# A change to a kernel

A Trainium2 kernel in Tile. Each change is traced through the code before it is run; then its result is given, and at the end why.

## The inputs

From the reference program:

~~~python
D_MODEL = 1024
BATCH = 1
SEQ = 1024
DEPTH = 1
MEM_LEN = 256
N_BRANCH = 4
BRANCH_WIDTH = D_MODEL // 4
RW_HEADS = 4
RW_HEAD_DIM = BRANCH_WIDTH // RW_HEADS
RW_DECAY_RANK = 64
RW_AAA_RANK = 64
RW_GATE_RANK = 160
RW_LN_EPS = 64e-5
RW_SHIFT_COLS = 3 * BRANCH_WIDTH + RW_DECAY_RANK + RW_AAA_RANK + RW_GATE_RANK
CONV_CH = BRANCH_WIDTH
CONV_WIDTH = 31
GLA_HEADS = 4
GLA_DK = BRANCH_WIDTH // 2 // GLA_HEADS
GLA_DV = BRANCH_WIDTH // GLA_HEADS
GLA_GATE_RANK = 16
GLA_TAU = 16.0
GLA_CHUNK = 64
GLA_EPS = 1e-5
FOX_HEADS = 4
FOX_HEAD_DIM = BRANCH_WIDTH // FOX_HEADS
FOX_BLOCK = 128
XA_HEADS = 4
XA_HEAD_DIM = D_MODEL // XA_HEADS
D_FF = ((8 * D_MODEL + 3 * 256 - 1) // (3 * 256)) * 256
ALPHA = (2.0 * DEPTH) ** 0.25
BETA = (8.0 * DEPTH) ** -0.25
LN_EPS = 1e-5
D_IN = sum(COL_SIZES)
kernel_name = "hybrid_rwkv7_conv_gla_fox_deepnorm"
_first_inputs = setup_inputs
_narrow_inputs = setup_inputs
~~~

The reference program's inputs, by name, type and shape:

~~~text
x: float32 [1, 1024, 1024]
mem: float32 [1, 256, 1024]
w_in: float32 [1, 1024, 7220]
rw_mu: float32 [1, 1056]
rw_w0: float32 [1, 256]
rw_w2: float32 [1, 64, 256]
rw_a0: float32 [1, 256]
rw_a2: float32 [1, 64, 256]
rw_g2: float32 [1, 160, 256]
rw_kk: float32 [1, 256]
rw_ka: float32 [1, 256]
rw_rk: float32 [1, 4, 64]
rw_ln_g: float32 [1, 256]
rw_ln_b: float32 [1, 256]
rw_up: float32 [1, 256, 1024]
cv_w: float32 [1, 31, 256]
cv_b: float32 [1, 256]
cv_ln_g: float32 [1, 256]
cv_ln_b: float32 [1, 256]
cv_up: float32 [1, 256, 1024]
gla_a2: float32 [1, 16, 128]
gla_ab: float32 [1, 128]
gla_ln_g: float32 [1, 256]
gla_up: float32 [1, 256, 1024]
fox_bf: float32 [1, 4]
fox_up: float32 [1, 256, 1024]
gate_b: float32 [1, 4, 1024]
w_out: float32 [1, 1024, 1024]
xa_wq: float32 [1, 1024, 1024]
xa_wk: float32 [1, 1024, 1024]
xa_wv: float32 [1, 1024, 1024]
xa_wo: float32 [1, 1024, 1024]
ffn_w1: float32 [1, 1024, 2816]
ffn_w3: float32 [1, 1024, 2816]
ffn_w2: float32 [1, 2816, 1024]
ln_g: float32 [1, 3, 1024]
ln_b: float32 [1, 3, 1024]
~~~

## The kernel

This version passes the check below. Parts that the changes do not touch are left out, as marked.

~~~python
import itertools
import math
from contextlib import ExitStack
import numpy as np
import concourse.bass as bass
import concourse.tile as tile
from concourse import mybir
from concourse._compat import with_exitstack
F32 = mybir.dt.float32
F32R = mybir.dt.float32r
BF16 = mybir.dt.bfloat16
U32 = mybir.dt.uint32
# ... lines 13 to 17 left out
DRAM = bass.MemoryType.DRAM
P = 128
T = 1024
D = 1024
KD = D // P
TH = 512
MEM = 256
NFF = 2816 // P
ALPHA = 2.0 ** 0.25
# ... lines 27 to 50 left out
def _consts():
# ... lines 52 to 54 left out
    def put(name, a):
        c[:, CC[name]:CC[name] + a.shape[1]] = a
# ... lines 57 to 76 left out
def hybrid_kernel(ctx, tc, io, out):
    nc = tc.nc
    mm = nc.tensor.matmul
    tt = nc.vector.tensor_tensor
    stt = nc.vector.scalar_tensor_tensor
# ... lines 82 to 84 left out
    wp = ctx.enter_context(tc.tile_pool(name="wp", bufs=2))
    pA = ctx.enter_context(tc.tile_pool(name="pA", bufs=16))
    pB = ctx.enter_context(tc.tile_pool(name="pB", bufs=9))
    pM = ctx.enter_context(tc.tile_pool(name="pM", bufs=8))
    stg = ctx.enter_context(tc.tile_pool(name="stg", bufs=3))
    cq_stack = ExitStack()
    cq = cq_stack.enter_context(tc.tile_pool(name="cq", bufs=1))
    dp = ctx.enter_context(tc.tile_pool(name="dp", bufs=1, space=DRAM))
    psg = ctx.enter_context(tc.tile_pool(name="psg", bufs=2, space=PSUM))
    bank = [0]
    def gps(name, shape=(P, TH), both=True):
        bank[0] = 1 - bank[0] if both else 0
        return psg.tile(list(shape), F32, tag=("g", "g2")[bank[0]], name=name)
# ... lines 98 to 111 left out
    def pc(name, i=0):
        return par[:, PC[name] + i:PC[name] + i + 1]
    ident = C("ident")
    hcol = C("bones")[:, 0::64]
    def load_consts():
# ... lines 117 to 125 left out
        nc.sync.dma_start(lv, io["levels"])
# ... lines 127 to 129 left out
        nc.sync.dma_start(cf, io["consts"][:, CC["ce"]:])
        nc.scalar.copy(ce, cf)
    def split(hi, lo, src, eng=nc.vector):
        nc.scalar.copy(hi, src)
        eng.tensor_tensor(out=lo, in0=src, in1=hi.bitcast(F32), op=ALU.subtract)
    def weight(src, pool=wp, th="whi", tl="wlo", eng=nc.vector, rp=wp, tr="raw"):
        raw = rp.tile([P, D], F32, tag=tr, name="wraw")
        nc.sync.dma_start(raw, src)
        hi = pool.tile([P, D], F32R, tag=th, name="whi")
        lo = pool.tile([P, D], F32R, tag=tl, name="wlo")
        split(hi, lo, raw, eng)
        return hi, lo
    def mm3(ps, pairs, start=True, stop=True, lag=99):
        n = len(pairs)
        for i in range(n + min(lag, n)):
            if i < n:
                mm(ps, lhsT=pairs[i][0], rhs=pairs[i][2], start=start and i == 0, stop=False)
            if i >= min(lag, n):
                lh, ll, rh, rl = pairs[i - min(lag, n)]
                mm(ps, lhsT=ll, rhs=rh, start=False, stop=False)
                latest[0] = mm(ps, lhsT=lh, rhs=rl, start=False, stop=stop and i == n + min(lag, n) - 1)
        return latest[0]
    latest = [None]
    def queued():
        return tc.issue_after(latest[0].ins)
    def drain(gen, n=None):
        while n is None or n > 0:
# ... lines 157 to 162 stand in the diff
        res = []
        for g in gens:
            next(g)
        yield
        for g in gens:
            drain(collect(g, res))
        return res
    def weave(fill, streams, n=1, idle=0, gate=None):
        live = [[g, None] for g in streams]
        while live or idle > 0:
            if not live:
                idle -= 1
            drain(fill, n)
            left = []
            for g in live:
                if g[1] is None or gate() >= g[1]:
                    with queued():
                        g[1] = next(g[0], g)
                if g[1] is not g:
                    left.append(g)
            live = left
    def run(gen):
        while True:
            try:
                next(gen)
            except StopIteration as e:
                return e.value
    def rstd(srcs, col, alloc, op, const, minus=(), order=ExitStack):
# ... lines 191 to 193 left out
        with order():
# ... lines 195 to 207 left out
        tt(out=e, in0=r, in1=r, op=ALU.mult)
        tt(out=e, in0=e, in1=v, op=ALU.mult)
        tsc(out=e, in0=e, scalar1=-0.5, scalar2=1.5, op0=ALU.mult, op1=ALU.add)
        tt(out=r, in0=r, in1=e, op=ALU.mult)
# ... lines 212 to 220 left out
    def hs(hf):
        return slice(hf * TH, (hf + 1) * TH)
    warm = stg.tile([P, TH], F32, tag="stg", name="warm")
    nc.vector.memset(warm, 0.0)
    ps = gps("ps_warm")
    for _ in range(3):
        mm(ps, lhsT=warm[:, 0:P], rhs=warm, start=True, stop=True)
    w_first = weight(io["wblk"][0])
    nc.sync.dma_start(par, io["params"])
    xraw = [pM.tile([P, T], F32, tag="M", name="xraw") for _ in range(KD)]
    xh = [pA.tile([P, T], F32R, tag="A", name="xh") for _ in range(KD)]
    xl = [pA.tile([P, T], F32R, tag="A", name="xl") for _ in range(KD)]
    for hf in range(2):
# ... lines 234 to 238 left out
    def project(src, evac, w=None, pieces=1, both=True):
        wh, wl = w or weight(src)
        for hf in range(2):
# ... lines 242 to 250 left out
    rkv = {n: [pB.tile([P, 2, TH], F32, tag="B", name=f"{n}{hf}") for hf in range(2)] for n in "rkv"}
    lo_in = {n: pB.tile([P, T], F32, tag="B", name=n) for n in ("xwa", "xg", "misc")}
# ... lines 253 to 262 left out
        tt(out=d0[:, 1:TH], in0=raw[:, 0:TH - 1], in1=raw[:, 1:TH], op=ALU.subtract)
        tt(out=d1, in0=raw[:, TH - 1:T - 1], in1=raw[:, TH:T], op=ALU.subtract)
        stt(out=d0, in0=d0, scalar=pc("mu", bi), in1=raw[:, 0:TH], op0=ALU.mult, op1=ALU.add)
        stt(out=d1, in0=d1, scalar=pc("mu", bi), in1=raw[:, TH:T], op0=ALU.mult, op1=ALU.add)
# ... lines 267 to 271 left out
    HK = KD // 2
    class Sevens:
        def __init__(self, ring, maker):
            self.ring, self.maker, self.made, self.used = ring, maker(self), [], 0
        def piece(self, src):
            pool, tag = self.ring[len(self.made) % len(self.ring)]
            t = pool.tile([P, 2, TH], F32R, tag=tag, name="piece")
            split(t[:, 0], t[:, 1], src)
            return t
        def top_up(self, n=99):
            while n > 0 and len(self.made) - self.used < len(self.ring):
                t = next(self.maker, None)
                if t is None:
                    return
                self.made.append(t)
                n -= 1
        def product(self, rh, alloc):
            self.top_up()
            ps = alloc()
            w, (h, l) = self.made[self.used], rh
            mm3(ps, [(w[:, 0, k * P:(k + 1) * P], w[:, 1, k * P:(k + 1) * P], h[k], l[k]) for k in range(HK)])
            self.used += 1
            return ps
        def seven(self, rhs, alloc, term, done):
            u, v = term()
            nc.scalar.copy(u, self.product(rhs[0], alloc))
            done(0, 0, u, self.product(rhs[1], alloc))
            tt(out=u, in0=u, in1=self.product(rhs[2], alloc), op=ALU.add)
            tt(out=v, in0=u, in1=self.product(rhs[3], alloc), op=ALU.add)
            ps = self.product(rhs[4], alloc)
            tt(out=u, in0=u, in1=ps, op=ALU.add)
            done(1, 1, v, ps)
            done(1, 0, u, self.product(rhs[5], alloc))
            done(0, 1, v, self.product(rhs[6], alloc))
    def comb(a, b, op):
        t = stg.tile([P, TH], F32, tag="stg", name="wcomb")
        nc.gpsimd.tensor_tensor(out=t, in0=a, in1=b, op=op)
        return t
    def sums(raws):
        a11, a21, a22 = raws[0][:, 0:TH], raws[1][:, 0:TH], raws[1][:, TH:]
        s1 = comb(a21, a22, ALU.add)
        s2 = comb(s1, a11, ALU.subtract)
        return s1, s2, comb(a11, a21, ALU.subtract)
    def plain(bi, w=None, between=None):
        raw = pM.tile([P, T], F32, tag="M", name="praw")
        g = project(io["wblk"][bi], lambda hf, ps: nc.scalar.copy(raw[:, hs(hf)], ps), w)
        drain(g, 1)
        if between:
            between()
        drain(g)
        shift(bi, raw)
    with ExitStack() as es:
        xtp = es.enter_context(tc.tile_pool(name="xtp", bufs=12))
        pairs0 = list(range(4, 8, 2)) + list(range(9, 9 + len(ST_BLOCKS), 2))
        def rows(u):
            pool, tag = (pM, "M") if u % 2 else (wp, "raw")
            raws = []
            for i in range(2):
                raws.append(pool.tile([P, D], F32, tag=tag, name="wraw"))
                nc.sync.dma_start(raws[i], io["wblk"][pairs0[u] + i])
            return raws
        def making(sv):
            nxt, ss = rows(0), None
# ... lines 335 to 378 left out
            t = pM.tile([P, 2, TH], F32, tag="M", name="term")
# ... lines 380 to 383 left out
            raws = [pM.tile([P, T], F32, tag="M", name="praw") for _ in range(2)]
            def done(i, l, a, ps):
                tt(out=raws[i][:, hs(l)], in0=a, in1=ps, op=ALU.add)
# ... lines 387 to 391 left out
            def done(i, l, a, ps):
                n = BLOCKS[b + i]
                t = pM.tile([P, TH], F32, tag="M", name="stg2")
                tt(out=t, in0=a, in1=ps, op=ALU.add)
                if n[0] == "c":
                    if n[1] == "b":
                        act(t, t, AF.Sigmoid)
                    held.setdefault(l, []).append(t)
                    if len(held[l]) < 2:
                        return
                    tt(out=t, in0=t, in1=held[l][0], op=ALU.mult)
                    n = "cu" + n[2]
                elif n[:2] == "fq":
                    act(t, t, AF.Copy, scale=0.125)
                nc.sync.dma_start(st_d[n][:, hs(l)], t)
            sv.seven(rhs0, bank0, term, done)
        for k in range(HK):
            t = pM.tile([P, TH], F32, tag="M", name="x12")
# ... lines 410 to 412 left out
    def rwkv(t1, ps1, fill):
# ... lines 414 to 419 left out
        AT = [t1.tile([P, 4, P], F32, tag=f"AT{c}", name=f"AT{c}") for c in range(4)]
# ... lines 421 to 447 left out
        def prepare(hf):
# ... lines 449 to 454 left out
            a, kk, sq = (pM.tile([P, 2, TH], F32, tag="M", name=n) for n in ("a", "kk", "sq"))
# ... lines 456 to 486 left out
            G = pM.tile([P, 4, 256], F32, tag="M", name="G")
# ... lines 488 to 525 left out
            y = pM.tile([P, 2, TH], F32, tag="M", name="y")
# ... lines 527 to 669 left out
            sq = pM.tile([P, 2, TH], F32, tag="M", name="ysq")
# ... lines 671 to 691 left out
        res = []
# ... lines 693 to 697 left out
        drain(fill)
# ... lines 699 to 709 left out
        s2 = es.enter_context(tc.tile_pool(name="s2", bufs=4))
# ... lines 711 to 715 left out
        act(tmp, tmp, AF.Exp, scale=-1.0)
        act(tmp, tmp, AF.Ln, bias=1.0)
        stt(out=dst, in0=x, scalar=0.0, in1=tmp, op0=ALU.min, op1=ALU.subtract)
# ... lines 719 to 721 left out
        def load(n):
            t = pB.tile([P, T], F32, tag="B", name=n)
            nc.sync.dma_start(t, st_d[n])
            return t
        gz = pB.tile([P, T], F32, tag="B", name="gz")
# ... lines 727 to 731 left out
                t = pB.tile([P, 2, TH], F32, tag="B", name="gin")
# ... lines 733 to 736 left out
        first = inputs(0)
        la = pB.tile([P, 8, P], F32, tag="B", name="la")
# ... lines 739 to 746 left out
        ke = pB.tile([P, T], F32, tag="B", name="ke")
        o = [pB.tile([P, T], F32, tag="B", name=f"go{b}") for b in range(2)]
        scm = []
        for _ in range(2):
            t = pB.tile([P, 2, 4, P], F32, tag="B", name="scm")
# ... lines 752 to 756 left out
        for hf in range(2):
# ... lines 758 to 859 left out
        fz = pB.tile([4, T], F32, tag="B", name="fz")
        nc.sync.dma_start(fz, fz_d)
        tsc(out=fz, in0=fz, scalar1=par[0:4, PC["foxb"]:PC["foxb"] + 1], scalar2=None, op0=ALU.add)
        tmp = pB.tile([4, T], F32, tag="B", name="fztmp")
# ... lines 864 to 892 left out
                    t = t2.tile([66, T], F32, tag="T", name=n)
# ... lines 894 to 896 left out
                    th = pB.tile([66, T], F32R, tag="B", name=n + "h")
# ... lines 898 to 900 left out
            vt = pB.tile([P, T], F32, tag="B", name="fvt")
            nc.sync.dma_start(vt, st_d[f"fv{p}"])
            vr = pB.tile([P, 8, P], F32, tag="B", name="fvr")
# ... lines 904 to 935 left out
        pr = pB.tile([P, T], F32, tag="B", name="fp")
# ... lines 937 to 943 left out
        pt = pB.tile([P, 8, P], F32, tag="B", name="fpt")
# ... lines 945 to 968 left out
    def conv(ps2):
        ys = []
        for b in range(2):
            u = pB.tile([P, T], F32, tag="B", name="cu")
            nc.sync.dma_start(u, st_d[f"cu{b}"])
            y = pB.tile([P, T], F32, tag="B", name="cy")
# ... lines 975 to 981 left out
        for hf in range(2):
# ... lines 983 to 986 left out
            sq = []
# ... lines 988 to 1002 left out
    class HL:
        def __init__(self, pool, tag, name, n=KD):
            self.h, self.l = [], []
            for lst in (self.h, self.l):
                for _ in range(n // 2):
                    t = pool.tile([P, 2, TH], F32R, tag=tag, name=name)
                    lst += [t[:, 0], t[:, 1]]
# ... lines 1010 to 1021 left out
    def up_weights(br, j, t2):
        raw = t2.tile([P, 256], F32, tag="uraw", name="uraw")
# ... lines 1024 to 1031 left out
    def first_branch(t2):
        y = values(0, t2)
        for j in range(KD):
            u = up_weights(0, j, t2)
            gh, gl = weight(io["wblk"][len(BLOCKS) + j])
            merged.append(pM.tile([P, T], F32, tag="M", name="merged"))
# ... lines 1038 to 1050 left out
    def other_branches(t2):
        for br in (1, 2, 3):
# ... lines 1053 to 1056 left out
            def ahead(n):
                while len(sgs) < min(n, len(todo)):
                    j, hf = todo[len(sgs)]
                    late = 3 in ready
                    t = (pB if late else t2).tile([P, TH], F32, tag="B" if late else "sg", name="gsig",
                                                  bufs=9 if late else 3)
# ... lines 1063 to 1076 left out
    def merge(t2):
        yield from first_branch(t2)
        others = other_branches(t2)
        for j in range(KD):
            yield from gate_block(16 + j, stg, "stg")
            for _ in range(10 if 3 in ready else 4):
                if next(others, None) is None:
                    break
                yield
        while True:
            r = next(others, others)
            if r is others:
# ... lines 1089 to 1091 left out
    with ExitStack() as es:
        ty = es.enter_context(tc.tile_pool(name="ty", bufs=2))
        ps2 = es.enter_context(tc.tile_pool(name="ps2", bufs=2, space=PSUM))
# ... lines 1095 to 1099 left out
        with tc.tile_pool(name="t2", bufs=1) as t2:
            cv = conv(ps2)
            next(cv)
            weave(pieces, [gla(t2, ps2), cv])
        with tc.tile_pool(name="t3", bufs=4) as t3:
            c_d = []
            weave(pieces, [collect(fox_decay(t3, ps2), c_d)])
            weave(pieces, [fox(t3, ps2, c_d[0])], FOX_PIECES)
        drain(pieces)
    cq_stack.close()
    t4 = ctx.enter_context(tc.tile_pool(name="t4", bufs=12))
    ps4 = ctx.enter_context(tc.tile_pool(name="ps4", bufs=4, space=PSUM))
    def proj_pairs(wh, wl, hl):
        return [(wh[:, k * P:(k + 1) * P], wl[:, k * P:(k + 1) * P], hl.h[k], hl.l[k]) for k in range(KD)]
# ... lines 1114 to 1125 stand in the diff
                self.eng.tensor_tensor(out=self.s, in0=a, in1=self.ap[j], op=ALU.add)
        def square(self, j, c, first):
            ap = self.ap[j]
            tt(out=ap, in0=ap, in1=c, op=ALU.subtract)
            t = self.tmp()[:, 0:self.w]
            act(t, ap, AF.Square)
            if first:
                self.acc = t
# ... lines 1134 to 1140 stand in the diff
                act(dst, ap, AF.Identity, scale=g, bias=b)
            else:
                nc.gpsimd.tensor_scalar(out=dst, in0=ap, scalar1=g, scalar2=b, op0=ALU.mult, op1=ALU.add)
        def steps(self, sink):
            q = self.alloc("ps_mean")[:, 0:self.w]
            with queued():
                mm(q, lhsT=C("ones1k"), rhs=self.s, start=True, stop=True)
            yield
            for j in range(KD):
                self.square(j, q, j == 0)
                yield
# ... lines 1152 to 1158 stand in the diff
            w, H = self.w, KD // 4
            if j < H:
                super().add(j)
            if j == H - 1:
                self.c = self.alloc("ps_mean")[:, 0:w]
                mm(self.c, lhsT=C("ones256"), rhs=self.s, start=True, stop=True)
                for i in range(H):
                    self.square(i, self.c, i == 0)
# ... lines 1167 to 1173 stand in the diff
        def finish(self, dst):
            last, acc = KD - 1, self.acc
            t = cp.tile([P, 1], F32, tag="warm", name="warm")
            act(t, acc[:, 0:1], AF.Sqrt)
            self.square(last, self.c, True)
            ds = (self.s1, self.ap[last])
            m = self.alloc("ps_mean")[:, 0:self.w]
            for i, d in enumerate(ds):
                mm(m, lhsT=C("ones1k"), rhs=d, start=i == 0, stop=i == 1)
            def centre(js):
                for j in js:
                    tt(out=self.ap[j], in0=self.ap[j], in1=m, op=ALU.subtract)
            root = rstd((acc, self.acc), C("ones1k", 1), self.alloc, ALU.add, LN_EPS, minus=ds)
            centre(range(KD - 2))
            res = []
            root = collect(root, res)
            next(root)
            centre(range(KD - 2, KD))
# ... lines 1192 to 1201 stand in the diff
        stt(out=dst, in0=xr, scalar=ALPHA, in1=ps, op0=ALU.mult, op1=ALU.add)
    mh += [HL(pB, "B", "mA"), HL(t4, "T", "mB")]
    for hf in range(2):
        for j in range(KD):
            split(mh[hf].h[j], mh[hf].l[j], merged[j][:, hs(hf)])
    x1 = [pM.tile([P, T], F32, tag="M", name="x1") for _ in range(KD)]
    x1_d = dp.tile([KD, P, T], F32, tag="x1_d", name="x1_d")
    xq = [HL(pB, "B", "x1A"), HL(t4, "T", "x1B")]
    def sink1(hf):
        def f(j, ap):
            nc.sync.dma_start(x1_d[j, :, hs(hf)], ap)
            split(xq[hf].h[j], xq[hf].l[j], ap)
# ... lines 1214 to 1216 left out
    def memory():
        mth, mtl = [], []
        for g in range(2):
            raw = wp.tile([P, 4, MEM], F32, tag="raw", name="mraw")
            nc.sync.dma_start(raw, io["memT"][4 * g:4 * g + 4].rearrange("k p m -> p k m"))
            h = pA.tile([P, 4, MEM], F32R, tag="A", name="memh")
            l = pA.tile([P, 4, MEM], F32R, tag="A", name="meml")
            split(h, l, raw)
            mth += [h[:, k] for k in range(4)]
            mtl += [l[:, k] for k in range(4)]
        def load(n):
            h, g = units[n]
            kw = dict(pool=pA, th="A", tl="A", rp=t4, tr="T") if n > 6 and n % 2 else {}
            if g < 2:
                return weight(io["xa_wk"][2 * h + g], **kw)
            return weight(io["xa_wv"][2 * h + g - 2], eng=nc.vector if g == 2 else nc.gpsimd, **kw)
        units = [(h, g) for h in range(4) for g in range(4)]
        ws = [load(0)]
        for n, (h, g) in enumerate(units):
# ... lines 1236 to 1239 left out
                    th_, tl_ = (pA.tile([P, 4, MEM], F32R, tag="A", name=n_) for n_ in ("kTh", "kTl"))
# ... lines 1241 to 1246 left out
            else:
                if h == 0 and g == 2:
                    for lst, n_ in ((vhi, "vh"), (vlo, "vl")):
                        lst.extend(pA.tile([P, D], F32R, tag="A", name=n_) for _ in range(2))
                if g == 2:
                    ps = gps("ps_v", (P, 2, MEM))
                for m in range(2):
                    ms = slice(m * P, (m + 1) * P)
                    for i in range(4):
                        k, cs = 4 * (g - 2) + i, slice(i * MEM, (i + 1) * MEM)
# ... lines 1257 to 1260 left out
                if g == 3:
                    cs = slice(h * MEM, (h + 1) * MEM)
# ... lines 1263 to 1268 left out
    side, mem = iter(()), memory()
    for hf in range(2):
        ln = Norm(x1, hs(hf), 0, sps)
        for j in range(KD):
# ... lines 1273 to 1278 left out
            drain(side, 3)
            if hf == 1 and j >= 2:
                drain(mem, 1)
        drain(side)
        side = ln.steps(sink1(hf))
    for n in (2, 2, 2, 2, 1, 1, 2, 2, 2, 2):
        drain(mem, 1)
        drain(side, n)
    drain(side)
    qh = [HL(pA, "A", "qA"), HL(pM, "M", "qB")]
    probs = t4.tile([P, 2, MEM], F32, tag="xp", name="xp", bufs=1)
    def attend(hf, h):
        def scores(i):
            ps = sps("ps_xs", (P, MEM))
            ts_ = slice(i * P, (i + 1) * P)
# ... lines 1294 to 1311 left out
        pth = t4.tile([P, 2, TH], F32R, tag="T", name="pth")
        ptl = t4.tile([P, 2, TH], F32R, tag="T", name="ptl")
# ... lines 1314 to 1316 left out
        with tc.issue_after(ins):
            for d in range(2):
                ps = sps("ps_xo")
                cs = slice((2 * h + d) * P, (2 * h + d + 1) * P)
# ... lines 1321 to 1324 left out
        for ps, pairs, _ in items:
            yield mm3(ps, pairs[0:4], True, False)
        for ps, pairs, evac in items:
# ... lines 1328 to 1330 left out
    def queries():
# ... lines 1332 to 1337 left out
        ws = [weight(io["xa_wq"][j]) for j in (KD - 2, KD - 1)]
        for hf in range(2):
            yield from gemms([item(ws[0], KD - 2, hf)])
            yield from gemms([item(ws[1], KD - 1, hf)])
    x2 = [pB.tile([P, T], F32, tag="B", name="x2") for _ in range(KD)]
    ln2 = []
    def outputs(hf):
        ws = []
# ... lines 1346 to 1350 left out
        for js in ((0, 1), (2,), (3,), (4,), (5,), (6,), (7,)):
# ... lines 1352 to 1356 left out
        for _ in range(n):
# ... lines 1358 to 1383 left out
    def diff(a, b):
        t = stg.tile([P, TH], F32, tag="stg", name="xdiff")
        nc.gpsimd.tensor_tensor(out=t, in0=a, in1=b, op=ALU.subtract)
        return t
    def sink2(hf):
        def f(j, ap):
            split(xf[hf].h[j], xf[hf].l[j], ap)
        return f
    def sums_of_x():
        xt.extend((HL(pA, "A", "xT12"), HL(t4, "T", "xT3", KD // 2)))
        for k in range(KD // 2):
            j = k + KD // 2
            b11, b12, b22 = x2[k][:, hs(0)], x2[k][:, hs(1)], x2[j][:, hs(1)]
            t1 = diff(b12, b11)
            split(xt[0].h[k], xt[0].l[k], t1)
            yield
            t2 = diff(b22, t1)
            split(xt[0].h[j], xt[0].l[j], t2)
            yield
            t3 = diff(b22, b12)
            split(xt[1].h[k], xt[1].l[k], t3)
            yield
    def ffn_weights(f, eng=nc.vector, **kw):
        return [weight(io[n][f], eng=eng, **kw) for n in ("ffn_w1", "ffn_w3")]
    early = dict(pool=pA, th="A", tl="A", rp=t4, tr="T")
    w13 = []
    side = ln2[0].steps(sink2(0))
    og = outputs(1)
    for _ in range(8):
        fill(og, 2)
        drain(side, 3)
        if len(w13) == 0 and _ == 6:
# ... lines 1416 to 1426 stand in the diff
            p.append(gps("ps_lead"))
            mm3(p[-1], proj_pairs(*w, xf[hf]))
            drain(side, m)
# ... lines 1430 to 1438 stand in the diff
        pool, tag = place or RING[len(made) % len(RING)]
        t = pool.tile([P, 2, TH], F32R, tag=tag, name="piece")
# ... lines 1441 to 1497 stand in the diff
            t = next(maker, None)
            if t is None:
# ... lines 1500 to 1525 stand in the diff
        used[0] += 1
# ... lines 1527 to 1565 stand in the diff
        drain(lead_up(f, 0, w13[f], ((1, 4), (4, 1), (1, 4), (4, 0))[f]))
        if f == 0:
            w13.append(ffn_weights(2, nc.gpsimd))
        if f == 1:
            w13.append(ffn_weights(3, nc.gpsimd, pool=pM, th="M", tl="M"))
    drain(side)
    side = sums_of_x()
    for f in reversed(range(LEAD)):
        g = lead_up(f, 1, w13[f] if f > 1 else ffn_weights(f), (2, 2))
        if f == 0:
            top_up(1)
            next(g)
            top_up(2)
        drain(g)
    drain(side)
    xt4 = HL(pA, "A", "xT4", HK)
    for k in range(HK):
# ... lines 1583 to 1604 stand in the diff
            tt(out=ps, in0=a, in1=ps, op=ALU.add)
# ... lines 1606 to 1677 stand in the diff
    o = {}
    off = {}
    n = 0
    for name, size in (("r", 256), ("k", 256), ("v", 256), ("xw", 64), ("xa", 64), ("xg", 160),
                       ("ca", 256), ("cb", 256), ("gq", 128), ("gk", 128), ("gv", 256), ("gr", 256),
                       ("gz", 16), ("fq", 256), ("fk", 256), ("fv", 256), ("fz", 4), ("gate", 4096)):
# ... lines 1684 to 1687 left out
    z = lambda m: np.zeros((D, m), w.dtype)
    blocks = []
    for b in BLOCKS:
        if b == "xwa":
            blocks.append(cols("xw", 0, 128))
        elif b == "xg":
            blocks.append(cols("xg", 0, 128))
        elif b == "misc":
            blocks.append(np.concatenate([cols("xg", 128, 32), cols("gz", 0, 16), z(16),
                                          cols("fz", 0, 4), z(60)], 1))
        elif b in ("gq", "gk"):
            blocks.append(cols(b))
        else:
            blocks.append(cols(b[:-1], int(b[-1]) * P))
    blocks += [cols("gate", j * P) for j in range(32)]
    def tiles(m):
        K, F = m.shape
        return m.reshape(K // P, P, F // P, P).transpose(2, 1, 0, 3).reshape(F // P, P, K)
    o["wblk"] = tiles(np.concatenate(blocks, 1))
    o["xT"] = f["x"][0].T.reshape(KD, P, T)
    o["memT"] = f["mem"][0].T.reshape(KD, P, MEM)
    for n in ("w_out", "xa_wq", "xa_wk", "xa_wo", "ffn_w1", "ffn_w3"):
# ... lines 1710 to 1715 left out
    def put(name, a):
        a = a.reshape(-1, P).T
        prm[:, PC[name]:PC[name] + a.shape[1]] = a
# ... lines 1719 to 1735 left out
def _build(arrays):
    import concourse.bacc as bacc
    nc = bacc.Bacc("TRN2", target_bir_lowering=False, num_devices=1, dynamic_dma_scratch_size=2048)
    io = {n: nc.dram_tensor(n, a.shape, mybir.dt.from_np(a.dtype), kind="ExternalInput").ap()
# ... lines 1740 to 1751 left out
~~~

## The check

Each version is built for the chip and then run in the instruction-level simulator with its race detector on. The run must end, and the outputs must be finite and agree with the reference within bounds. A version can fail by a data race, a semaphore race, a deadlock, NaN or inf, wrong values, a read of memory that it has not written, or a refusal by the build. The simulator fills memory that was never written with NaN and refuses most reads of bytes that still belong to an earlier tile. Tile gives a tile its slot at its first write; tiles of one tag take their slots in the order in which the code first writes them, while other ready work may be reordered; a deadlock over slots is found when the kernel is built. The race detector takes semaphore waits and drains, with what follows from them, as order. Queue order serves between TensorE's matmuls and transposes, except in the row-tile case below; on another engine it does not order a compute instruction's write after an earlier compute instruction's read, whatever the distance. It also counts as data races, when nothing orders them, two engines on one PSUM bank and 32-partition quadrant, reads included; two matmuls from different row tiles of one tiling mode into one bank and quadrant; and two Pool instructions in which different Q7 cores both read or both write the same 16 partitions, the cores being counted from each operand's start partition. A wait on an engine's compute instruction covers its earlier compute instructions. Most reads of SBUF or PSUM bytes last written under another tensor's name are refused, padding included.

## Change 1, to the kernel above

~~~diff
--- before.py
+++ after.py
@@ -157,6 +157,10 @@
             if next(gen, gen) is gen:
                 return
             n = n if n is None else n - 1
+    def collect_all(gen, res):
+        for x in gen:
+            res.append(x)
+            yield
     def collect(gen, res):
         res.append((yield from gen))
     def both(gens):
@@ -1114,12 +1118,13 @@
     def sps(name, shape=(P, TH)):
         return ps4.tile(list(shape), F32, tag="s", name=name)
     class Norm:
-        def __init__(self, tiles, sl, idx, alloc, eng=nc.vector, sq=None, tmp=None):
-            self.ap = [t[:, sl] for t in tiles]
+        def __init__(self, tiles, sl, idx, alloc, eng=nc.vector, sq=None, tmp=None, order=range(KD), room=None):
+            self.ap, self.order = [tiles[j][:, sl] for j in order], order
             self.w = sl.stop - sl.start
             self.idx, self.alloc, self.eng, self.sq = idx, alloc, eng, sq or eng
             self.tmp = tmp or (lambda: stg.tile([P, TH], F32, tag="stg", name="lnq"))
-            self.s = t4.tile([P, TH], F32, tag="lns", name="lns", bufs=1)[:, 0:self.w]
+            self.room = room or (lambda: t4.tile([P, TH], F32, tag="lns", name="lns", bufs=1))
+            self.s = self.room()[:, 0:self.w]
         def add(self, j):
             if j:
                 a = self.ap[0] if j == 1 else self.s
@@ -1134,7 +1139,8 @@
             else:
                 (self.sq if j < KD // 2 else self.eng).tensor_tensor(out=self.acc, in0=self.acc, in1=t, op=ALU.add)
         def affine(self, j, rs, dst=None, on_act=False):
-            ap, g, b = self.ap[j], pc("lng", 8 * self.idx + j), pc("lnb", 8 * self.idx + j)
+            n = 8 * self.idx + self.order[j]
+            ap, g, b = self.ap[j], pc("lng", n), pc("lnb", n)
             dst = ap if dst is None else dst
             tt(out=ap, in0=ap, in1=rs, op=ALU.mult)
             if on_act:
@@ -1152,7 +1158,7 @@
             rs = yield from rstd([self.acc], C("ones1k", 1), self.alloc, ALU.add, LN_EPS, order=queued)
             for j in range(KD):
                 self.affine(j, rs)
-                sink(j, self.ap[j])
+                sink(self.order[j], self.ap[j])
                 yield
     class LastNorm(Norm):
         def add(self, j):
@@ -1167,7 +1173,7 @@
             if j >= H and j < KD - 1:
                 self.square(j, self.c, False)
                 if j == H + 1:
-                    self.s1 = t4.tile([P, TH], F32, tag="lns", name="lns", bufs=1)[:, 0:w]
+                    self.s1 = self.room()[:, 0:w]
                 if j > H:
                     a = self.ap[H] if j == H + 1 else self.s1
                     self.eng.tensor_tensor(out=self.s1, in0=a, in1=self.ap[j], op=ALU.add)
@@ -1192,10 +1198,11 @@
             drain(root)
             rs = res[0]
             for j in range(0, KD, 2):
-                o = t4.tile([P, 2, TH], F32, tag="T", name="lno")[:, :, 0:self.w]
+                o = pM.tile([P, 2, TH], F32, tag="M", name="lno")[:, :, 0:self.w]
                 for i in range(2):
                     self.affine(j + i, rs, o[:, i], i == 1)
-                nc.sync.dma_start(dst[j:j + 2].rearrange("j p t -> p j t"), o)
+                n = self.order[j]
+                nc.sync.dma_start(dst[n:n + 2].rearrange("j p t -> p j t"), o)
     def residual(dst, src, ps):
         xr = t4.tile([P, TH], F32, tag="xr", name="xr", bufs=2)
         nc.sync.dma_start(xr, src)
@@ -1416,11 +1423,64 @@
             w13.append(ffn_weights(0, **early))
     fill(og, 1)
     drain(side)
+    LEAD, NP = 4, NFF // 2
     hid = {}
-    LEAD = 4
-    def hid_tile(f, hf, pool=pM, tag="M"):
-        hid[f, hf] = pool.tile([P, 2, TH], F32R, tag=tag, name="hid")
-        return hid[f, hf]
+    hid_d = [[dp.tile([2, P, TH], F32, tag=f"hid_d{i}_{m}", name=f"hid_d{i}_{m}") for m in range((NP + 1) // 2)]
+             for i in range(7)]
+    sum_d = [[dp.tile([2, P, D], F32, tag=f"sum_d{i}_{m}", name=f"sum_d{i}_{m}") for m in range((NP + 1) // 2)]
+             for i in range(2)]
+    def hid_half(f, hf):
+        if f not in hid:
+            hid[f] = pM.tile([P, 2, TH], F32, tag="M", name="hid")
+        return hid[f][:, hf]
+    def hidden_sums(n):
+        a, b = hid.pop(2 * n), hid.pop(2 * n + 1)
+        sub = nc.gpsimd.tensor_tensor
+        t = pM.tile([P, 2, TH], F32, tag="M", name="hsum")
+        u = pM.tile([P, 2, TH], F32, tag="M", name="hsum")
+        b11, b12, b21, b22 = a[:, 0], a[:, 1], b[:, 0], b[:, 1]
+        def put(i, ap):
+            nc.sync.dma_start(hid_d[i][n // 2][n % 2], ap)
+        put(0, b11)
+        put(1, b21)
+        sub(out=t[:, 0], in0=b12, in1=b11, op=ALU.subtract)
+        put(3, t[:, 0])
+        put(6, b22)
+        yield
+        sub(out=t[:, 1], in0=b22, in1=t[:, 0], op=ALU.subtract)
+        put(2, t[:, 1])
+        yield
+        sub(out=u[:, 0], in0=b22, in1=b12, op=ALU.subtract)
+        put(4, u[:, 0])
+        yield
+        sub(out=u[:, 1], in0=b21, in1=t[:, 1], op=ALU.subtract)
+        put(5, u[:, 1])
+        yield
+    def weight_sums():
+        for n in range(NP):
+            e, o = (pM.tile([P, D], F32, tag="M", name="w2raw") for _ in range(2))
+            for i, t in enumerate((e, o)):
+                nc.sync.dma_start(t, io["ffn_w2"][2 * n + i])
+            yield
+            yield
+            a11, a21, a12, a22 = e[:, 0:TH], e[:, TH:], o[:, 0:TH], o[:, TH:]
+            for x, y, z, op in ((a22, a21, a22, ALU.add), (a21, a11, a21, ALU.subtract),
+                                (a11, a22, a11, ALU.subtract), (a12, a12, a11, ALU.subtract)):
+                nc.gpsimd.tensor_tensor(out=x, in0=y, in1=z, op=op)
+                if x is a11:
+                    nc.sync.dma_start(sum_d[0][n // 2][n % 2], e)
+                yield
+            nc.sync.dma_start(sum_d[1][n // 2][n % 2], o)
+    ready_sums = []
+    def sums_aside():
+        ws = weight_sums()
+        while True:
+            if ready_sums:
+                yield from hidden_sums(ready_sums.pop(0))
+                continue
+            next(ws, None)
+            yield
+    aside = sums_aside()
     def lead_up(f, hf, ws, steps=(0, 0)):
         p = []
         for w, m in zip(ws, steps):
@@ -1430,9 +1490,7 @@
             yield
         s = t4.tile([P, TH], F32, tag="xp", name="hs", bufs=1)
         act(s, p[0], AF.Silu)
-        tt(out=s, in0=s, in1=p[1], op=ALU.mult)
-        t = hid_tile(f, hf)
-        split(t[:, 0], t[:, 1], s)
+        tt(out=hid_half(f, hf), in0=s, in1=p[1], op=ALU.mult)
     RING = ((pB, "B"), (wp, "whi"), (wp, "wlo"), (wp, "whi"), (wp, "wlo"))
     made, used = [], [0]
     def piece(src, place=None, eng=nc.vector):
@@ -1441,57 +1499,29 @@
         split(t[:, 0], t[:, 1], src, eng)
         return t
     def rows(n, u):
-        pool, tag = (pM, "M") if u > 1 and u % 2 == 0 else (wp, "raw")
+        pool, tag = (pM, "M") if u % 2 else (wp, "raw")
         raws = []
         for i in range(2):
             raws.append(pool.tile([P, D], F32, tag=tag, name="wraw"))
             nc.sync.dma_start(raws[i], io[n[0]][n[1] + i])
         return raws
     pairs_f = list(range(LEAD, NFF, 2))
-    units = [("ffn_w2", f) for f in reversed(range(0, LEAD, 2))]
-    for f in pairs_f:
-        units.append(("ffn_w1", f))
-        if LEAD < f < NFF - 2:
-            units.append(("ffn_w2", f - 2))
-        units.append(("ffn_w3", f))
+    units = [(w, f) for f in pairs_f for w in ("ffn_w1", "ffn_w3")]
     def making():
         nxt, ss = rows(units[0], 0), None
-        for u, (n, f) in enumerate(units):
+        for u in range(len(units)):
             raws = nxt
             more = u + 1 < len(units)
-            if n == "ffn_w2":
-                for i in range(4):
-                    yield piece(raws[i % 2][:, i // 2 * TH:i // 2 * TH + TH])
-                    if i == (3 if u < 2 else 0):
-                        nxt = rows(units[u + 1], u + 1)
-                if ss is None and units[u + 1][0] != "ffn_w2":
-                    ss = sums(nxt)
-                continue
-            s1, s2, s3 = ss
             a = [r[:, i * TH:(i + 1) * TH] for r in raws for i in range(2)]
-            if f == NFF - 2:
-                late.append(a)
-                for src in (a[0], a[1], s2, s3, a[3]):
-                    yield piece(src)
-                    if src is a[0] and more:
-                        nxt = rows(units[u + 1], u + 1)
-                ss = sums(nxt) if more else None
-                continue
+            s1, s2, s3 = ss or sums(raws)
             yield piece(a[0])
             if more:
                 nxt = rows(units[u + 1], u + 1)
             for src in (a[1], s2, s1, s3, a[3]):
                 yield piece(src)
-            s4 = comb(a[1], s2, ALU.subtract)
-            t = piece(s4)
-            ss = sums(nxt) if more and units[u + 1][0] != "ffn_w2" else None
+            t = piece(comb(a[1], s2, ALU.subtract))
+            ss = sums(nxt) if more else None
             yield t
-        for a in late:
-            s1 = comb(a[2], a[3], ALU.add)
-            yield piece(s1)
-            s2 = comb(s1, a[0], ALU.subtract)
-            yield piece(comb(a[1], s2, ALU.subtract))
-    late = []
     maker = making()
     def top_up(n=99):
         while n > 0 and len(made) - used[0] < len(RING):
@@ -1500,26 +1530,9 @@
                 return
             made.append(t)
             n -= 1
-    def down(f, hfs, first=False):
-        for jh in range(2):
-            top_up(1)
-            w = made[used[0]:used[0] + 2]
-            for j in range(HK):
-                cs = slice(j * P, (j + 1) * P)
-                for hf in hfs:
-                    ps = gps("ps_w2")
-                    mm3(ps, [(w[i][:, 0, cs], w[i][:, 1, cs], hid[f + i, hf][:, 0], hid[f + i, hf][:, 1])
-                             for i in range(2)])
-                    xs = x2[HK * jh + j][:, hs(hf)]
-                    if first:
-                        stt(out=xs, in0=xs, scalar=ALPHA, in1=ps, op0=ALU.mult, op1=ALU.add)
-                    else:
-                        tt(out=xs, in0=xs, in1=ps, op=ALU.add)
-                if j < HK - 1:
-                    top_up(1)
-            used[0] += 2
     def product(rh, alloc):
         top_up()
+        drain(aside, 1)
         ps = alloc()
         w, (h, l) = made[used[0]], rh
         mm3(ps, [(w[:, 0, k * P:(k + 1) * P], w[:, 1, k * P:(k + 1) * P], h[k], l[k]) for k in range(HK)])
@@ -1527,39 +1540,25 @@
         return ps
     def term():
         return t4.tile([P, TH], F32, tag="xr", name="term", bufs=2)
-    def seven(alloc, done):
+    def seven(alloc, done, hook=None):
+        ps = []
+        def nxt():
+            i = len(ps)
+            if hook:
+                hook(i)
+            ps.append(product(rhs[i], alloc))
+            return ps[i]
         u = term()
-        nc.scalar.copy(u, product(rhs[0], alloc))
-        done(0, 0, u, product(rhs[1], alloc))
-        tt(out=u, in0=u, in1=product(rhs[2], alloc), op=ALU.add)
+        nc.scalar.copy(u, nxt())
+        done(0, 0, u, nxt())
+        tt(out=u, in0=u, in1=nxt(), op=ALU.add)
         v = term()
-        tt(out=v, in0=u, in1=product(rhs[3], alloc), op=ALU.add)
-        ps = product(rhs[4], alloc)
-        tt(out=u, in0=u, in1=ps, op=ALU.add)
-        done(1, 1, v, ps)
-        done(1, 0, u, product(rhs[5], alloc))
-        done(0, 1, v, product(rhs[6], alloc))
-    def five(alloc, done, terms, after=(None, None)):
-        u, v = terms[0](), None
-        nc.scalar.copy(u, product(rhs[0], alloc))
-        done(0, 0, u, product(rhs[1], alloc))
-        tt(out=u, in0=u, in1=product(rhs[2], alloc), op=ALU.add)
-        if after[0]:
-            after[0]()
-        v = terms[1]()
-        tt(out=v, in0=u, in1=product(rhs[4], alloc), op=ALU.add)
-        if after[1]:
-            after[1]()
-        done(1, 0, v, product(rhs[5], alloc))
-        return u, v
-    def two(alloc, done, u, v):
-        ps = product(rhs[3], alloc)
-        tt(out=u, in0=u, in1=ps, op=ALU.add)
-        done(1, 1, v, ps)
-        drain(side, 2)
-        done(0, 1, u, product(rhs[6], alloc))
-        drain(side, 2)
-    halves = (hs(0), hs(1))
+        tt(out=v, in0=u, in1=nxt(), op=ALU.add)
+        q = nxt()
+        tt(out=u, in0=u, in1=q, op=ALU.add)
+        done(1, 1, v, q)
+        done(1, 0, u, nxt())
+        done(0, 1, v, nxt())
     side = ln2[1].steps(sink2(1))
     w13.append(ffn_weights(1, nc.gpsimd, **early))
     for f in range(LEAD):
@@ -1583,22 +1582,11 @@
         t = diff(x2[k + HK][:, hs(0)], xt[0].h[k + HK].bitcast(F32))
         nc.gpsimd.tensor_tensor(out=t, in0=t, in1=xt[0].l[k + HK].bitcast(F32), op=ALU.subtract)
         split(xt4.h[k], xt4.l[k], t)
-    for f in reversed(range(0, LEAD, 2)):
-        down(f, (0, 1), f == LEAD - 2)
+    ready_sums.extend(range(LEAD // 2))
     def quarter(x, i):
         return x.h[HK * i:HK * i + HK], x.l[HK * i:HK * i + HK]
     rhs = (quarter(xf[0], 0), quarter(xf[0], 1), quarter(xt[0], 1), quarter(xt[0], 0), quarter(xt[1], 0),
            quarter(xt4, 0), quarter(xf[1], 1))
-    w2p = {}
-    def resident(fs, place, eng):
-        raws = {}
-        for f in fs:
-            raws[f] = t4.tile([P, D], F32, tag="T", name="wraw")
-            nc.sync.dma_start(raws[f], io["ffn_w2"][f])
-        for i in range(2):
-            for f in fs:
-                w2p[f, i] = piece(raws[f][:, i * TH:(i + 1) * TH], place, eng)
-                yield
     gate = {}
     def gate_of(f):
         def done(i, l, a, ps):
@@ -1606,72 +1594,183 @@
             act(ps, ps, AF.Silu)
             gate[f, i, l] = ps
         return done
-    def hidden(f, place=()):
+    def hidden(f):
         def done(i, l, a, ps):
             x = t4.tile([P, TH], F32, tag="xp", name="hs", bufs=1)
             tt(out=x, in0=a, in1=ps, op=ALU.add)
-            tt(out=x, in0=x, in1=gate[f, i, l], op=ALU.mult)
-            t = hid_tile(f + i, l, *place)
-            split(t[:, 0], t[:, 1], x)
+            tt(out=hid_half(f + i, l), in0=x, in1=gate[f, i, l], op=ALU.mult)
         return done
     def bank_s():
         return sps("ps_w1")
     def bank_g():
         return gps("ps_w3")
+    ORDER = (0, 1, 2, 4, 5, 3)
+    w2v = io["ffn_w2"].rearrange("(n i) p c -> n i p c", i=2)
+    c0, c1 = slice(0, TH), slice(TH, D)
+    def count(m):
+        return min(2, NP - 2 * m)
+    def weights_of(p, m):
+        n = count(m)
+        i, c = {0: (0, c0), 1: (1, c0), 5: (1, c1)}.get(p, (None, None))
+        if i is None:
+            i, c = {2: (0, c0), 4: (0, c1), 6: (1, c0), 3: (1, c1)}[p]
+            src = sum_d[i][m][0:n, :, c]
+        else:
+            src = w2v[2 * m:2 * m + n, i, :, c]
+        return src.rearrange("n p c -> p n c")
+    def load(src, n, pool, tag, w=TH):
+        t = pool.tile([P, 2, TH], F32, tag=tag, name="draw")[:, 0:n, 0:w]
+        nc.sync.dma_start(t, src)
+        return t
+    loads = [(p, m) for p in ORDER for m in range((NP + 1) // 2)]
+    fetched = []
+    def fetch(n):
+        while len(fetched) < min(n, len(loads)):
+            p, m = loads[len(fetched)]
+            place = (t4, "T") if len(fetched) < 2 else (pA, "A")
+            fetched.append((load(weights_of(p, m), count(m), *place),
+                            load(hid_d[p][m][0:count(m)].rearrange("n p t -> p n t"), count(m), *place)))
+    RING_W = ((wp, "whi"), (wp, "wlo"), (wp, "whi"), (wp, "wlo"), (pB, "B"))
+    RING_R = ((pM, "M"), (pM, "M"), (pM, "M"), (pA, "A"), (pA, "A"))
+    steps_d = [(p, n) for p in ORDER for n in range(NP)]
+    made_d, used_d = [], [0]
+    def make_d(n):
+        while n > 0 and len(made_d) < len(steps_d) and len(made_d) - used_d[0] < len(RING_W):
+            p, k = steps_d[len(made_d)]
+            i = ORDER.index(p) * ((NP + 1) // 2) + k // 2
+            fetch(i + 4)
+            w, r = (t[:, k % 2] for t in fetched[i])
+            r_lo = nc.gpsimd if p == 3 else nc.vector
+            made_d.append((piece(w, RING_W[len(made_d) % 5]), piece(r, RING_R[len(made_d) % 5], r_lo)))
+            n -= 1
+    w_last = []
+    def last_weights():
+        for m in range((NP + 1) // 2):
+            t = load(weights_of(6, m), count(m), wp, "raw")
+            yield
+            for n in range(count(m)):
+                w_last.append(piece(t[:, n], (t4, "T")))
+                yield
+    def banks():
+        return [a("ps_d") for a in (gps, sps, gps, sps)]
+    def block_product(p, each=lambda: None):
+        ps = banks()
+        for n in range(NP):
+            make_d(99)
+            w, r = made_d[used_d[0]]
+            for j in range(HK):
+                cs = slice(j * P, (j + 1) * P)
+                mm3(ps[j], [(w[:, 0, cs], w[:, 1, cs], r[:, 0], r[:, 1])], n == 0, n == NP - 1)
+            used_d[0] += 1
+            each()
+        return ps
+    def before_down(i):
+        if i == 2:
+            fetch(2)
+        elif i > 3:
+            make_d(1)
     LAST = NFF - 2
-    for f in pairs_f[:-1]:
+    for f in pairs_f:
         seven(bank_s, gate_of(f))
-        if f > LEAD:
-            down(f - 2, (0,) if f == LAST - 2 else (0, 1))
-        seven(bank_g, hidden(f))
-    uv1 = five(bank_s, gate_of(LAST), (term, term))
-    t3 = []
-    def term3():
-        if not t3:
-            t = t4.tile([P, 2, TH], F32, tag="T", name="term")
-            t3.extend((t[:, 0], t[:, 1]))
-        return t3.pop(0)
-    uv3 = five(bank_g, hidden(LAST, (t4, "T")), (term3, lambda: t3.pop(0)),
-               (lambda: drain(resident((LAST - 2, LAST - 1), (pA, "A"), nc.gpsimd)),
-                lambda: drain(resident((LAST, LAST + 1), (t4, "T"), nc.vector))))
+        seven(bank_g, hidden(f), before_down if f == LAST else None)
+        ready_sums.append(f // 2)
+    drain(aside, 5)
     def sink3(sl):
         def f(j, ap):
             nc.sync.dma_start(out[j, :, sl], ap)
         return f
-    side = iter(())
     def tmp():
-        return t4.tile([P, TH], F32, tag="T", name="lnq")
-    for n, sl in enumerate((slice(0, 512), slice(512, 768), slice(768, 1024))):
-        hf, w = sl.start // TH, sl.stop - sl.start
-        ts_ = slice(sl.start - hf * TH, sl.stop - hf * TH)
-        if n == 1:
-            two(bank_s, gate_of(LAST), *uv1)
-            two(bank_g, hidden(LAST, (t4, "T")), *uv3)
-        fs = list(range(NFF - (4 if n == 0 else 6), NFF))
-        ln = Norm(x2, sl, 2, gps, sq=nc.gpsimd, tmp=tmp) if n < 2 else LastNorm(x2, sl, 2, gps, tmp=tmp)
-        def mms(ps, j, fs, start, stop):
-            cs = slice(j % HK * P, (j % HK + 1) * P)
-            mm3(ps, [(w2p[f, j // HK][:, 0, cs], w2p[f, j // HK][:, 1, cs],
-                      hid[f, hf][:, 0, ts_], hid[f, hf][:, 1, ts_]) for f in fs], start, stop)
-        ahead = 3 if n < 2 else 1
-        for js in (range(ahead), *((j,) for j in range(ahead, KD))):
-            ps = [(sps if j != 2 else gps)("ps_w2")[:, 0:w] for j in js]
-            if len(js) > 1:
-                for j, p in zip(js, ps):
-                    mms(p, j, fs[:-2], True, False)
-            for j, p in zip(js, ps):
-                mms(p, j, fs[-2:] if len(js) > 1 else fs, len(js) == 1, True)
-                tt(out=x2[j][:, sl], in0=x2[j][:, sl], in1=p, op=ALU.add)
-                ln.add(j)
-                drain(side, 2 if n == 1 else 3)
-            if n == 0:
-                if js[0] == 0:
-                    rest = resident((LAST - 4, LAST - 3), (pA, "A"), nc.vector)
-                drain(rest, 1)
-        drain(side)
-        if n < 2:
-            side = ln.steps(sink3(sl))
-    ln.finish(out[:, :, sl])
+        return pA.tile([P, TH], F32, tag="A", name="lnq")
+    def four(name):
+        ts = [pA.tile([P, 2, TH], F32, tag="A", name=name) for _ in range(2)]
+        return [t[:, i] for t in ts for i in range(2)]
+    def scaled(js, sl, add):
+        for j, a in zip(js, add):
+            x = x2[j][:, sl]
+            stt(out=x, in0=x, scalar=ALPHA, in1=a, op0=ALU.mult, op1=ALU.add)
+    def added(js, sl, ps):
+        for j, q in zip(js, ps):
+            x = x2[j][:, sl]
+            tt(out=x, in0=x, in1=q, op=ALU.add)
+    lows, highs = range(HK), range(HK, KD)
+    u = four("du")
+    for a, q in zip(u, block_product(0)):
+        nc.scalar.copy(a, q)
+    scaled(lows, hs(0), u)
+    ln = Norm(x2, hs(0), 2, gps, sq=nc.gpsimd, tmp=tmp)
+    early_w = last_weights()
+    turns = [0]
+    def make_last():
+        turns[0] += 1
+        if turns[0] % 2:
+            drain(early_w, 1)
+    added(lows, hs(0), block_product(1, make_last))
+    for j in lows:
+        ln.add(j)
+    for a, q in zip(u, block_product(2, make_last)):
+        tt(out=a, in0=a, in1=q, op=ALU.add)
+    v = four("dv")
+    for a, b, q in zip(v, u, block_product(4, make_last)):
+        tt(out=a, in0=b, in1=q, op=ALU.add)
+    scaled(highs, hs(0), v)
+    scaled(highs, hs(1), v)
+    added(highs, hs(0), block_product(5, make_last))
+    drain(early_w)
+    for j in highs:
+        ln.add(j)
+    side = ln.steps(sink3(hs(0)))
+    ps = block_product(3, lambda: drain(side, 1))
+    added(highs, hs(1), ps)
+    for a, q in zip(u, ps):
+        tt(out=a, in0=a, in1=q, op=ALU.add)
+    scaled(lows, hs(1), u)
+    W = TH // 2
+    sls = [slice(TH + i * W, TH + (i + 1) * W) for i in range(2)]
+    place = tuple(highs) + tuple(lows)
+    def last_pieces(i):
+        for m in range((NP + 1) // 2):
+            n = count(m)
+            t = load(hid_d[6][m][0:n, :, i * W:(i + 1) * W].rearrange("n p t -> p n t"), n, wp, "raw", W)
+            r = pA.tile([P, 2, 2, W], F32R, tag="A", name="piece")
+            split(r[:, 0, 0:n], r[:, 1, 0:n], t, nc.gpsimd)
+            yield from ((r[:, 0, k], r[:, 1, k]) for k in range(n))
+    ps = [sps("ps_d", (P, 2, W)) for _ in range(2)]
+    ln = Norm(x2, sls[0], 2, gps, sq=nc.gpsimd, tmp=tmp, order=place)
+    rest = last_pieces(1)
+    rs_b = []
+    for n, (rh, rl) in enumerate(last_pieces(0)):
+        for j in lows:
+            cs = slice(j * P, (j + 1) * P)
+            w = w_last[n]
+            for i, (a, b) in enumerate(((w[:, 0, cs], rh), (w[:, 1, cs], rh), (w[:, 0, cs], rl))):
+                latest[0] = mm(ps[j // 2][:, j % 2], lhsT=a, rhs=b, start=n == i == 0 and j % 2 == 0,
+                               stop=n == NP - 1 and i == 2 and j % 2 == 1)
+        drain(side, 1)
+        if n < HK:
+            ln.add(n)
+        else:
+            drain(collect_all(rest, rs_b), 2)
+    drain(side)
+    drain(collect_all(rest, rs_b))
+    for j in lows:
+        added((j,), sls[0], (ps[j // 2][:, j % 2],))
+        ln.add(HK + j)
+    side = ln.steps(sink3(sls[0]))
+    lnb = LastNorm(x2, sls[1], 2, gps, tmp=tmp, order=place, room=tmp)
+    for j in highs:
+        lnb.add(j - HK)
+    for j in lows:
+        cs = slice(j * P, (j + 1) * P)
+        q = sps("ps_d")[:, 0:W]
+        half = [(w_last[n][:, 0, cs], w_last[n][:, 1, cs], *rs_b[n]) for n in range(NP)]
+        mm3(q, half[0:NP // 2], True, False)
+        drain(side, 3)
+        mm3(q, half[NP // 2:], False, True)
+        added((j,), sls[1], (q,))
+        lnb.add(HK + j)
+        drain(side, 3)
+    drain(side)
+    lnb.finish(out[:, :, sls[1]])
 def _pack(inp):
     f = {k: np.asarray(v) for k, v in inp.items()}
     w = f["w_in"][0]
~~~

### Trace

1. Hunks in order.
- `collect_all`: a new generator helper.
- `Norm`: gains `order` and `room`; `self.ap` is permuted, and affine and sink go through `self.order`.
- `LastNorm`: `s1` comes from `room`; `lno` moves from t4 "T" to pM "M"; the output index is `self.order[j]`.
- `hid`: one F32 tile [P,2,TH] per f. New DRAM tiles `hid_d` (7×6) and `sum_d` (2×6). New generators `hidden_sums`, `weight_sums` and `sums_aside`.
- `rows`: odd units use pM. `units` holds only w1 and w3; `making` calls `sums` for its first unit.
- `down`, `five`, `two`, `resident` and `w2p` are removed. `seven` gains `hook`, and `product` drains `aside`.
- New down projection: `fetch`, `make_d`, `last_weights`, `block_product`. A packed last product uses two (P,2,W) PSUM tiles; the norm tail is reordered.

2. Algebra. With `a11,a21 = e` halves and `a12,a22 = o` halves, the four Pool ops give a22=S1=A21+A22, a21=S3=A11-A21, a11=S2=S1-A11, a12=S4=A12-S2. `sum_d[0]` therefore holds (S2,S3) and `sum_d[1]` holds (S4,S1). The e DMA is issued after a11 is final; a12 then only reads a11. `weights_of` maps 2→S2, 4→S3, 6→S4, 3→S1. `hid_d` holds 2=T2, 4=T3, 3=T1, 5=B21-T2 and 6=B22. The pairs are P6=S2T2, P7=S3T3, P5=S1T1, A22(B21-T2) and S4B22.

3. Assembly. Low rows, first half: ALPHA·x + P1 + P2. u = P1+P6 and v = u+P7. High rows start from v in both halves, then take product 5 (first half) and product 3 (second half). u += P5 goes to low rows, second half, then product 6 is added. These are the four Winograd outputs, and each x2 block is scaled once. The removed `first` scaling is replaced by `scaled`.

4. Is every DRAM sum written before it is fetched? Products number 18·7=126, each with one `aside` turn. Ten hidden sums take 40 turns, leaving 86. `weight_sums` needs 6 turns per n, 11·6+1=67, so it ends in time. `hook(6)` calls `make_d` with k=2, i=1, hence `fetch(5)`: at most m=4, pairs 8 and 9. Pair 9 was put during the last gate products. m=5 is fetched after `drain(aside, 5)`, which runs pair 10's four steps. For m=5, `count` is 1, so the unwritten second plane is never read.

5. pM slots (8). Lead: hid 0..3 (4) plus `w13[3]` (4) make 8. Start of the main part: hid 4, t and u 2, `rows` of unit 1 2: 8, with e,o not yet loaded, because `ready_sums` holds two pairs first. Middle trip: a,b 2, t,u 2, paused e,o 2, odd rows 2: 8. New hid tiles begin only after the second hidden product, nine products after the append, whereas `hidden_sums` needs four turns. Odd rows never overlap the next odd rows, since one even unit lies between. Last: hid 2, t,u 2, three R pieces: 7. Exactly full at worst, but within 8.

6. wp and pB rings at the hooks. Pieces 119..125 serve the last `seven`, all already made at hook 4. Pending 123, 124, 125 sit in whi, wlo, B. `RING_W` takes whi at hook 4, wlo at hook 5 and whi at hook 6, after 123 is consumed: two per tag. B is x2's eight plus one piece.

7. t4 "T" (12) and pA (16). At hook 2 the live rhs tiles are xT12 8, xT4 4 (both pA), xT3 4 (T) and the high half of xf[1] 4; the allocation of xf is left out, but T holds at most 8 plus four fetched. At hook 4 xT12 is finished, so four pA loads fit. In the blocks pA holds fetched 8, R 2, u 2 and v 2 (14); in block 3 v is gone and the two `lnq` tiles take its place. T later holds eleven `w_last` pieces, which is why `lno` left it. In the last product `rs_b` takes six pA tiles, with room left.

8. stg (3 slots). `top_up(1)` at f==0 now runs `sums`, so s1, s2, s3 hold three slots; `top_up(2)` makes only a[1] and s2. The `xt4` loop then calls `diff`, a fourth stg tile in code order. Is that a cycle? `sums_of_x` does not add to it: its twelve yields are spent over f=3,2,1. s1 is released by piece 3 (whi) and s3 by piece 4 (wlo). Those slots were held by the f=0 weights and need no diff. Neither split reads xt4. Other ready work may be scheduled ahead, so pieces 3 and 4 can free two slots, and each diff frees its own after its split. No wait depends on itself, although it relies on that reordering.

9. PSUM. `banks()` takes one g, one g2 and two s; the next block takes the other slots, and `ln.steps` in block 3 uses the freed g slots. In the packed product `start=n == i == 0 and j % 2 == 0` clears the bank once at j even. The Trainium skill's PSUM page says a later matmul onto cleared bits overwrites, so j odd starts correctly; columns are disjoint and both sums accumulate after. The halves are read after the last n, behind Tile's waits.

10. Operands. `hidden_sums` and `weight_sums` run on Pool with SBUF operands only; `added` has one PSUM input. `hid_half` writes F32 from one SBUF and one PSUM input. `last_pieces` splits only `0:n`.

11. Norm order. `place` is 4..7,0..3; adds 0..3 read high rows, complete after block 3, and adds 4..7 follow `added`. `finish` writes n=4,6,0,2 with pairs intact. Dropping a `collect_all` wrapper does not close `rest`, which stays named; 7·2≥11 turns fill `rs_b`.

12. Weighing. No value, range or engine fault is found. The riskiest place is stg in step 8, closed by `for src in (a[1], s2, s1, s3, a[3])`, whose s1 and s3 pieces can go ahead of the diffs; next is pM at exactly eight. If this fails, a slot deadlock is likeliest. The forecast is a pass.

Verdict before the run: it passes the check (chance of passing: 66 in 100).

### Result

The version passed the check. It also gave the right result on a Trainium2 chip.

## Why change 1 passed

A near version produced NaN or inf:

~~~text
NonfiniteError: hid_d0_5_11996 has 65536 nan elements, 100%
~~~

From that version to this one:

~~~diff
--- before.py
+++ after.py
@@ -1474,12 +1474,10 @@
     ready_sums = []
     def sums_aside():
-        ws, turn = weight_sums(), 0
+        ws = weight_sums()
         while True:
             if ready_sums:
                 yield from hidden_sums(ready_sums.pop(0))
                 continue
-            turn += 1
-            if turn % 2:
-                next(ws, None)
+            next(ws, None)
             yield
     aside = sums_aside()
@@ -1677,4 +1675,5 @@
         seven(bank_g, hidden(f), before_down if f == LAST else None)
         ready_sums.append(f // 2)
+    drain(aside, 5)
     def sink3(sl):
         def f(j, ap):
@@ -1696,5 +1695,5 @@
     lows, highs = range(HK), range(HK, KD)
     u = four("du")
-    for a, q in zip(u, block_product(0, lambda: drain(aside, 1))):
+    for a, q in zip(u, block_product(0)):
         nc.scalar.copy(a, q)
     scaled(lows, hs(0), u)
~~~

The place most easily broken is the last hidden pair's trip through DRAM. `ready_sums.append(f // 2)` queues pair 10 after the final product, so no `drain(aside, 1)` inside `product` is left to run its `put` calls. The hooks have made three steps, k = 0, 1, 2, and fetched m = 0 to 4. The first `make_d(99)` of `block_product(0)` then makes k = 3 and k = 4; for k = 4, i = 2, so `fetch(i + 4)` loads `hid_d[0][5]`.

`drain(aside, 5)` keeps this right: pair 10's four turns run first, and `put(0, b11)` comes in the first of them.

The near version lacked that line and passed `lambda: drain(aside, 1)` as `each`, which runs at the end of a trip, after `make_d(99)`. The load thus stood before the write in the code, and Tile had no earlier write to order it after. The message fits: `count(5)` is 1, and 1·128·512 = 65536 elements, all NaN, in `hid_d0_5`. The deciding rule, that unwritten memory holds NaN, is the check's; the order is the code's.

The trace in hindsight. Step 4 decided it: it set the fetch of m=5 against `drain(aside, 5)`, the line whose absence the near run shows. Recounted: hook 6 reaches `fetch(5)`, 126 products leave 86 free turns against 67 needed, and pair 10 takes four turns. The build settles step 8's doubt over the three stg slots, where s2 too stays held until `comb(a[1], s2, ...)`, and step 5's count of exactly eight. Step 7 rested on the left-out allocation of xf.

To carry over. When a producer runs in spare turns of a generator and a prefetch reads its DRAM tiles, count for the last item whether its write is issued in the code before the prefetch that reaches it, including the steps made ahead before the first product.
